# A change to a kernel

A Trainium2 kernel in Tile. Each change is traced through the code before it is run; then its result is given, and at the end why.

## The inputs

From the reference program:

~~~python
D_MODEL = 1024
BATCH = 1
SEQ = 1024
DEPTH = 2
DEC_BATCH = 8
DEC_SEQ = 8
PAST_LEN = 8192
PAGE_SIZE = 128
N_MIXERS = 2
N_A = (DEPTH + 1) // 2
N_B = DEPTH // 2
CONV_A = 3
CONV_B = 31
D_FF = ((8 * D_MODEL // 3 + 255) // 256) * 256
PLE_DIM = 256
RMS_EPS = 1e-6
LN_EPS = 1e-5
kernel_name = "hybrid_shortconv_conformer_decoder_step"
_first_inputs = setup_inputs
_narrow_inputs = setup_inputs
_drawn_inputs = setup_inputs
def setup_inputs(seed: int = 0) -> dict:
    key = jax.random.key(seed)
    ks = iter(jax.random.split(key, 40))
    f32 = jnp.float32
    D = D_MODEL
    def nrm(shape, scale):
        return jax.random.normal(next(ks), shape, f32) * scale
    def gain(shape):
        return 1.0 + nrm(shape, 0.01)
    return {
        "x_prompt": nrm((BATCH, SEQ, D), 1.0),
        "x_sample": nrm((DEC_BATCH, DEC_SEQ, D), 1.0),
        "p_prompt": nrm((DEPTH, BATCH, SEQ, PLE_DIM), 1.0),
        "p_sample": nrm((DEPTH, DEC_BATCH, DEC_SEQ, PLE_DIM), 1.0),
        "state_conv_a": nrm((N_A, DEC_BATCH, CONV_A - 1, D), 1.0),
        "state_conv_b": nrm((N_B, DEC_BATCH, CONV_B - 1, D), 0.5),
        "g_mix": gain((DEPTH, D)),
        "g_ffn": gain((DEPTH, D)),
        "g_ple": gain((DEPTH, D)),
        "g_final": gain((D,)),
        "a_w_in": nrm((N_A, D, 3 * D), D ** -0.5),
        "a_conv": nrm((N_A, CONV_A, D), CONV_A ** -0.5),
        "a_w_out": nrm((N_A, D, D), D ** -0.5),
        "b_w_pw1": nrm((N_B, D, 2 * D), D ** -0.5),
        "b_b_pw1": nrm((N_B, 2 * D), 0.01),
        "b_conv": nrm((N_B, CONV_B, D), CONV_B ** -0.5),
        "b_b_conv": nrm((N_B, D), 0.01),
        "b_ln_g": gain((N_B, D)),
        "b_ln_b": nrm((N_B, D), 0.01),
        "b_w_pw2": nrm((N_B, D, D), D ** -0.5),
        "b_b_pw2": nrm((N_B, D), 0.01),
        "ffn_w_gu": nrm((DEPTH, D, 2 * D_FF), D ** -0.5),
        "ffn_w_down": nrm((DEPTH, D_FF, D), D_FF ** -0.5),
        "ple_w_gate": nrm((DEPTH, D, D), D ** -0.5),
        "ple_w_proj": nrm((DEPTH, PLE_DIM, D), PLE_DIM ** -0.5),
    }
def setup_inputs(seed=0):
    import zlib
    import numpy as np
    out = dict(_first_inputs(seed))
    spreads = {}
    factors = {}
    for name, (base, spread) in spreads.items():
        noise = np.random.default_rng([zlib.crc32(name.encode()), seed]).standard_normal(out[name].shape)
        drawn = base * np.exp(spread * noise) if base else spread * noise
        out[name] = __import__('jax').numpy.asarray(drawn.astype(out[name].dtype))
    for name, factor in factors.items():
        out[name] = (out[name] * factor).astype(out[name].dtype)
    return out
def setup_inputs(seed=0):
    out = dict(_narrow_inputs(seed))
    wider = {'g_mix': 3.67,
     'g_ffn': 8.83,
     'g_ple': 12.0,
     'g_final': 6.4,
     'b_b_pw1': 5.84,
     'b_b_conv': 8.81,
     'b_ln_g': 12.0,
     'b_ln_b': 12.0,
     'b_b_pw2': 11.21}
    for name, times in wider.items():
        mean = out[name].mean()
        out[name] = (mean + times * (out[name] - mean)).astype(out[name].dtype)
    return out
def setup_inputs(seed=0):
    import zlib
    import numpy as np
    out = dict(_drawn_inputs(seed))
    spreads = {}
    factors = {'g_ple': 2.738}
    for name, (base, spread) in spreads.items():
        noise = np.random.default_rng([zlib.crc32(name.encode()), seed]).standard_normal(out[name].shape)
        drawn = base * np.exp(spread * noise) if base else spread * noise
        out[name] = __import__('jax').numpy.asarray(drawn.astype(out[name].dtype))
    for name, factor in factors.items():
        out[name] = (out[name] * factor).astype(out[name].dtype)
    return out
~~~

## The kernel

This version passes the check below. Parts that the changes do not touch are left out, as marked.

~~~python
from collections import deque
from contextlib import ExitStack
import math
import numpy as np
import concourse.bacc as bacc
import concourse.bass as bass
import concourse.tile as tile
from concourse import mybir
from concourse._compat import with_exitstack
from concourse.bass_utils import run_bass_kernel_spmd
F32 = mybir.dt.float32
F32R = mybir.dt.float32r
# ... lines 13 to 15 left out
P = 128
D = 1024
KD = D // P
# ... lines 19 to 22 left out
SEQ = 1024
NS = 8
LS = 8
T = SEQ + NS * LS
CA = 3
CB = 31
HALF = 512
TB = T - HALF
RMS_EPS = 1e-6
LN_EPS = 1e-5
POOL_TAPS = 7
# ... lines 34 to 36 left out
for _name, _n in (
    ("g_mix", 2 * KD), ("g_ffn", 2 * KD), ("g_ple", 2 * KD), ("g_final", KD),
# ... lines 39 to 44 left out
LA = CA - 1
LB = CB - 1
UA0_COLS = LA + SEQ + NS * (LA + LS)
SMP_A = LA + SEQ
UA_COLS = LB + HALF
UB_COLS = LB + HALF + NS * (LB + LS)
SMP_B = LB + HALF
# ... lines 52 to 57 stand in the diff
WH = KH * P
N_MIX = 4 * KD
N_UNITS_0 = N_MIX + 3 * KF
N_PLE = KD + KP
N_PW1 = 2 * KD
N_UNITS_1 = KD + 3 * KF + KD
N_UNITS = N_UNITS_0 + N_PLE + N_PW1 + KP + N_UNITS_1
class Group:
    def __init__(self, off, n, chunks, base, width):
        self.off, self.n, self.chunks, self.base, self.width = off, n, chunks, base, width
GJ = Group(0, T, [(0, 288), (288, 512), (800, 288)], 224, 1536)
GA = Group(0, HALF, [(0, HALF)], 0, 512)
GB = Group(HALF, TB, [(0, TB // 2), (TB // 2, TB // 2)], HALF - TB // 2, 1024)
GS = Group(0, T, [(0, TH // 2), (TH // 2, TH // 2)], HALF - TH // 2, 1024)
GB1 = Group(HALF, 320, [(0, 320)], 0, 512)
GB2 = Group(HALF + 320, TB - 320, [(0, TB - 320)], 0, 512)
def hidden_order(split):
    starts = np.cumsum([0] + split).tolist()
    ops = [("up", i) for i in range(split[0])]
    for b, n in enumerate(split):
        nxt = range(starts[b + 1], starts[b + 2]) if b + 1 < len(split) else range(0)
        if len(nxt):
            ops.append(("up", nxt[0]))
        ops.append(("down", b, starts[b], n))
        ops += [("up", i) for i in nxt[1:]]
# ... lines 83 to 92 left out
        self.engine, self.fixed, self.column, self.at = engine, fixed, column, 0.0
# ... lines 94 to 101 left out
        self.at = max(self.at, other.at)
# ... lines 103 to 109 left out
class Net:
    RAW, RING = 2, 3
    FIRST = slice(0, 2 * P), slice(2 * P, KD * P)
    def __init__(self, ctx, tc, xT, wall, pT, sa, sb, vecs, yT, sa_p, sa_s, sb_p, sb_s):
# ... lines 114 to 119 left out
        rest = list(range(N_UNITS - N_UNITS_1, N_UNITS))
        pw1 = middle[-N_PW1:]
        self.order = first + middle + middle[:-N_PW1] + proj[:1] + pw1 + proj[1:] + 2 * rest + rest[-KD:]
        self.raw, self.hi, self.lo = {}, {}, {}
# ... lines 124 to 126 left out
        self.pairs, self.cell = {}, {}
        self.to_stage = deque((u, i) for u in dict.fromkeys(self.order[len(first):]) for i in range(2))
        self.staged, self.staging, self.stage_raw = {}, None, deque()
        self.stage_slots, self.stage_at, self.stage_ends = None, 0.0, False
        self.bg = deque()
        self.spare = []
        self.slots = deque(["w"] * self.RING)
        self.shift_late = True
        self.sums_split = True
        self.lanes = [deque(), deque()]
        self.lane_cost = [0.0, HALF_TILE]
        self.pe_later = []
    def wtile(self, name, slot, dtype=F32):
        return self.pw.tile([P, KD * P], dtype, name=name, tag=f"w{slot}", bufs=1)
# ... lines 141 to 162 left out
    def prep_first(self, piece):
        nc = self.nc
        for u in range(2):
            if piece == 0:
                self.hi[u], self.lo[u] = self.wpair()
            c = self.FIRST[piece]
            nc.scalar.activation(self.hi[u][:, c], self.raw[u][:, c], AF.Copy)
            (nc.gpsimd if piece else nc.vector).tensor_tensor(
                self.lo[u][:, c], self.raw[u][:, c], self.hi[u][:, c].bitcast(F32), ALU.subtract)
        self.n_prep = 2
    def prep_to(self, n):
        nc = self.nc
        while self.n_prep < min(n, self.limit):
            u = self.n_prep
            self.fetch_to(u + 1)
            raw = self.raw.pop(u)
            kind = self.slots[0]
            self.slots.rotate(-1)
            if kind == "w":
                hi, lo = self.wpair()
            else:
                hi, lo = (
# ... lines 185 to 187 left out
            nc.scalar.activation(hi, raw, AF.Copy)
            if self.order[u] in self.staged:
                nc.sync.dma_start(lo.bitcast(F32), self.staged[self.order[u]])
            else:
                nc.gpsimd.wait(nc.scalar)
                nc.gpsimd.tensor_tensor(lo, raw, hi.bitcast(F32), ALU.subtract)
            self.hi[u], self.lo[u] = hi, lo
            self.n_prep += 1
            self.fetch_to(u + 1 + self.RAW + len(self.spare))
            self.hi.pop(u - len(self.slots), None)
            self.lo.pop(u - len(self.slots), None)
    def stage(self, flush=False):
        nc = self.nc
        if self.stage_slots is None or not flush and nc.tensor.at < self.stage_at:
            return
        self.stage_at = max(self.stage_at + self.STAGE_EVERY, nc.tensor.at - self.STAGE_EVERY / 2)
# ... lines 204 to 206 left out
        if done is not None:
            (u, i), lo = done
            if u not in self.staged:
                self.staged[u] = self.pd.tile([P, KD * P], F32, name=f"dlo{u}")
            nc.scalar.dma_start(self.staged[u][:, i * WH:(i + 1) * WH], lo)
        fetch = self.to_stage and not self.stage_ends
        if self.stage_raw and (len(self.stage_raw) == len(raws) - 2 or not fetch):
# ... lines 214 to 216 left out
            nc.scalar.activation(hi, raw, AF.Copy)
            nc.gpsimd.wait(nc.scalar)
            nc.gpsimd.tensor_tensor(raw.bitcast(F32R), raw, hi.bitcast(F32), ALU.subtract)
            self.staging = u, raw
        if fetch:
# ... lines 222 to 225 left out
            self.stage_raw.append(((u, i), raw))
    def stage_with(self, his=None, raws=None):
# ... lines 228 to 230 left out
        self.stage_slots, self.stage_at = his and (deque(his), deque(raws)), self.nc.tensor.at
        self.stage_ends = False
    def stage_tiles(self, pool, a, b):
        return [lambda name, dtype, i=i: pool.tile([P, WH], dtype, name=name, tag=f"s{i}", bufs=1) for i in range(a, b)]
    ORDER = "A11", "S2", "S3", "S1", "S4", "A12", "A22"
    ORDER_0 = "A11", "A12", "S2", "S3", "S1", "S4", "A22"
    def pair_fetch(self, i):
        raw = [self.wtile("wraw", k) for k in range(2)]
        self.pairs[i] = {
            n: t[:, c * WH:(c + 1) * WH] for t, n, c in zip(
                (raw[0], raw[0], raw[1], raw[1]), ("A11", "A12", "A21", "A22"), (0, 1, 0, 1))}
        for k, t in enumerate(raw):
            self.nc.sync.dma_start(t, self.wall[N_MIX + 2 * i + k])
    def pair_sums(self, i):
        nc = self.nc
        p = self.pairs[i]
        s = self.pws.tile([P, 4, WH], F32, name="ws", tag="s", bufs=1)
        for k in range(4):
            p[f"S{k + 1}"] = s[:, k]
        for d, a, b, op in ("S1", "A21", "A22", ALU.add), ("S2", "S1", "A11", ALU.subtract), (
                "S4", "A12", "S2", ALU.subtract), ("S3", "A11", "A21", ALU.subtract):
            nc.vector.tensor_tensor(p[d], p[a], p[b], op)
    def pair_cell(self, i, name):
        nc = self.nc
        pool, tag = self.ring[0]
        self.ring.rotate(-1)
        w = pool.tile([P, 2, WH], F32R, name="w7", tag=tag, bufs=1)
        src = self.pairs[i][name]
        nc.scalar.activation(w[:, 0], src, AF.Copy)
# ... lines 260 to 267 stand in the diff
                        ps[:, GS.base + c:GS.base + c + n], w[:, h, k * P:(k + 1) * P], x[:, part, c:c + n],
                        start=(k == 0 and i == 0), stop=(k == len(xs) - 1 and i == 2),
                    )
            self.stage()
    def block(self, g, ps, blk, x, first, last):
        u, s = divmod(blk, KD)
        whi = self.hi[u][:, s * P:(s + 1) * P]
        wlo = self.lo[u][:, s * P:(s + 1) * P]
        for i, (w, part) in enumerate(((whi, 0), (whi, 1), (wlo, 0))):
            for c, n in g.chunks:
                self.nc.tensor.matmul(
                    ps[:, g.base + c:g.base + c + n], w,
                    x[part][:, c:c + n] if isinstance(x, tuple) else x[:, part, c:c + n],
                    start=(first and i == 0), stop=(last and i == 2),
                )
    def psum(self, g):
        return self.pps.tile([P, max(g.width, self.PSW)], F32, name="ps", tag="ps")
    def item(self, g, rhs, mid=()):
        ps = self.psum(g)
        for k, x in enumerate(rhs):
            self.prep_to(self.blk // KD + len(self.slots))
            self.block(g, ps, self.blk, x, k == 0, k == len(rhs) - 1)
            self.blk += 1
            self.stage()
            for at, f in mid:
                if at == k:
                    f()
        self.nc.vector.wait(self.nc.tensor)
        return ps[:, g.base:g.base + g.n]
    def pair(self, g, rhs):
        ps = [self.psum(g) for _ in range(2)]
        self.prep_to(self.blk // KD + len(self.slots))
        for k, x in enumerate(rhs):
# ... lines 301 to 303 left out
        return [p[:, g.base:g.base + g.n] for p in ps]
# ... lines 305 to 313 left out
        live = [i for i in range(2) if self.lanes[i]]
# ... lines 315 to 324 left out
    def after(self, ahead=None):
        self.later()
        nc = self.nc
        while ahead is not None and max(
                nc.vector.at - ahead, nc.gpsimd.at - ahead - self.POOL_AHEAD) < nc.tensor.at:
            step = self.next_bg()
            if step is None:
                break
            step[1]()
    def drain(self):
        while True:
            step = self.next_bg()
            if step is not None:
                step[1]()
            elif self.pe_later:
# ... lines 340 to 342 left out
    def vec(self, name, j, n=1):
        c = _V[name] + j * n
        return self.v[:, c:c + n]
    def split(self, dst, src, scale=None):
        nc = self.nc
        nc.scalar.activation(dst[:, 0], src, AF.Copy, scale=1.0 if scale is None else scale)
        if scale is None:
            nc.vector.tensor_tensor(dst[:, 1], src, dst[:, 0].bitcast(F32), ALU.subtract)
        else:
            nc.vector.scalar_tensor_tensor(
                dst[:, 1], src, scale, dst[:, 0].bitcast(F32), ALU.mult, ALU.subtract)
    def tmp(self, g, name="t"):
        return self.pt.tile([P, self.TW], F32, name=name, tag="t")[:, :g.n]
    def hs(self, g, j):
        return self.h[j][:, g.off:g.off + g.n]
    def norm_split(self, g, j, gain, by_pool=False):
        if self.pYA is not None and g is GA:
            y = self.pYA.tile([P, 2, HALF], F32R, name="hna", tag="YA")
        else:
            y = self.pY.tile([P, 2, self.YW], F32R, name="hn", tag="Y")[:, :, :g.n]
        if by_pool:
            t = self.tmp(g, "hg")
            self.nc.scalar.activation(y[:, 0], self.hs(g, j), AF.Copy, scale=gain)
            self.nc.scalar.activation(t, self.hs(g, j), AF.Copy, scale=gain)
            self.nc.gpsimd.tensor_tensor(y[:, 1], t, y[:, 0].bitcast(F32), ALU.subtract)
        else:
            self.split(y, self.hs(g, j), gain)
        return y
    def norm_stat(self, g, j, eng=None):
        nc = self.nc
        eng = eng or nc.gpsimd
        acc = self.sqacc[:, g.off:g.off + g.n]
        if j == 0:
            nc.scalar.activation(acc, self.hs(g, j), AF.Square)
        else:
            sq = self.tmp(g, "sq")
            nc.scalar.activation(sq, self.hs(g, j), AF.Square)
            eng.tensor_tensor(acc, acc, sq, ALU.add)
    def halves(self, g, src):
        if not self.sums_split:
            return [src]
        hi, lo = (
            self.pt.tile([P, self.TW], F32R, name=n, tag="t")[:, :g.n] for n in ("sh", "sl"))
        self.nc.scalar.activation(hi, src, AF.Copy)
        self.nc.vector.tensor_tensor(lo, src, hi.bitcast(F32), ALU.subtract)
        return hi, lo
    def ones_mm(self, ps, parts, c):
        for i, x in enumerate(parts):
            w = self.ones if len(parts) == 1 else self.ones_r
            self.nc.tensor.matmul(ps, w, x[:, c], start=(i == 0), stop=(i == len(parts) - 1))
    def rsqrt(self, v, out, g):
        nc = self.nc
        e = self.tmp(g, "nt")
# ... lines 396 to 398 left out
        nc.vector.scalar_tensor_tensor(out, e, 1.5, out, ALU.add, ALU.mult)
    def sum_p(self, g, parts, use):
        for i, (c, n) in enumerate(g.chunks):
            if not self.PSW:
                ps = self.pps.tile([P, 512], F32, name="st", tag=f"m{i % 2}", bufs=1)[:, :n]
            else:
                ps = self.pps.tile([P, self.PSW], F32, name="ps", tag="ps")[:, :n]
            self.ones_mm(ps, parts, slice(c, c + n))
            use(ps, slice(c, c + n))
    def rms(self, g, begin, end):
# ... lines 409 to 411 left out
        def two():
            v = self.sqacc if g is GJ else self.tmp(g, "nv")
            self.sum_p(g, self.parts, lambda ps, c: nc.vector.tensor_scalar(
                v[:, c], ps, 1.0 / D, RMS_EPS, ALU.mult, ALU.add))
            self.rsqrt(v, self.rg(g), g)
        return (begin, one), (end, two)
    def rg(self, g):
        return self.r[:, g.off:g.off + g.n]
    def add_h(self, g, j, ps, bias=None):
        h = self.hs(g, j)
        if bias is None:
            self.nc.vector.tensor_tensor(h, ps, h, ALU.add)
        else:
            self.nc.vector.scalar_tensor_tensor(h, ps, bias, h, ALU.add, ALU.add)
    def mixer_a(self, y):
        nc = self.nc
        g = GJ
        r = self.rg(g)
        self.r2 = self.pu0.tile([P, T], F32, name="r2", bufs=1)
        acts = {}
        def up(f):
            u = self.pu0.tile([P, UA0_COLS], F32, name="u0", tag="u0")
# ... lines 434 to 446 stand in the diff
                psb = self.item(g, y, self.rms(g, 1, 4))
                b = self.tmp(g)
                nc.scalar.activation(b, psb, AF.Copy)
                psb = b
                nc.vector.tensor_tensor(self.r2, r, r, ALU.mult)
            for o, i in ((u[:, LA:LA + SEQ], self.r2[:, :SEQ]), (usm[:, :, LA:], smp(self.r2[:, SEQ:]))):
                nc.gpsimd.tensor_tensor(o, o, i, ALU.mult)
            nc.sync.dma_start(self.sa_p[f], u[:, SEQ:SEQ + LA])
            nc.sync.dma_start(smp(self.sa_s[f]), usm[:, :, LS:])
            w = self.vec("a_conv", f, CA)
            q = self.tmp(g)
            for k in reversed(range(CA)):
                for o, i in ((q[:, :SEQ], u[:, k:k + SEQ]), (smp(q[:, SEQ:]), usm[:, :, k:k + LS])):
                    if k == CA - 1:
                        nc.scalar.activation(o, i, AF.Copy, scale=w[:, k:k + 1])
                    else:
                        nc.vector.scalar_tensor_tensor(o, i, w[:, k:k + 1], o, ALU.mult, ALU.add)
            nc.gpsimd.tensor_tensor(q, q, r, ALU.mult)
            if f:
                psb = self.item(g, y)
            nc.vector.tensor_tensor(q, psb, q, ALU.mult)
            a = self.pX.tile([P, 2, T], F32R, name="act", tag="X")
            self.split(a, q)
            acts[f] = a
        self.hidden(g, MIX_SPLIT, up, acts, js=MIX_J, last=self.mixer_end)
    def mixer_end(self, i, ps):
# ... lines 473 to 517 stand in the diff
            if op[0] == "up":
                up(op[1])
                continue
            _, b, k0, n = op
            for i, j in enumerate(js):
                ps = self.item(g, [acts[k0 + i] for i in range(n)])
                if last and b == len(split) - 1:
                    last(i, ps)
                    continue
                self.add_h(g, j, ps)
                if b == len(split) - 1:
                    out.append(self.norm_split(g, j, self.vec(gain, layer * KD + j)))
                    self.norm_stat(g, j)
                self.after(bg)
        return out
    def ffn0_up(self, early):
        nc = self.nc
        g, lo, up = GJ, slice(0, TH), slice(TH, T)
        r = self.rg(g)
        self.parts = [self.pt.tile([P, T], F32R, name=n, tag="t") for n in ("sh", "sl")]
        def halves():
            nc.scalar.activation(self.parts[0], self.sqacc, AF.Copy)
            nc.vector.tensor_tensor(self.parts[1], self.sqacc, self.parts[0].bitcast(F32), ALU.subtract)
        (_, _), (_, factors) = self.rms(g, 0, 0)
        for f in range(KF):
# ... lines 543 to 546 left out
            t, s = self.tmp(g), self.tmp(g, "s")
            def go(a, b):
                ps = self.psum(GS)
                self.product(ps, self.cell.pop((f, a)), [self.right[b, k] for k in range(KH)])
                return ps[:, GS.base:GS.base + TH]
            def add(d, a, b):
                nc.vector.tensor_tensor(d, a, b, ALU.add)
            def next_weights(m):
# ... lines 555 to 571 stand in the diff
                halves()
            next_weights(1)
            add(s[:, lo], go("S3", "T3"), t[:, up])
            next_weights(2)
            q = go("S1", "T1")
            if f == 0:
                factors()
            add(t[:, up], q, t[:, up])
            add(s[:, up], q, s[:, lo])
# ... lines 581 to 583 left out
            add(t[:, up], go("S4", "B22"), t[:, up])
            next_weights(4)
            if f:
                add(t[:, lo], go("A12", "B21"), t[:, lo])
# ... lines 588 to 590 left out
            nc.vector.tensor_tensor(s[:, up], s[:, up], r[:, up], ALU.mult)
            add(s[:, lo], go("A22", "T4"), s[:, lo])
            next_weights(6)
            nc.vector.tensor_tensor(s[:, lo], s[:, lo], r[:, lo], ALU.mult)
            nc.vector.tensor_tensor(t, t, s, ALU.mult)
            self.ad[f] = self.pd.tile([P, T], F32, name=f"ad{f}")
            nc.sync.dma_start(self.ad[f], t)
    def act_load(self, queue):
        f = len(self.acts)
        low, high = (pool.tile([P, T], F32R, name="act", tag=tag, bufs=1) for pool, tag in self.places.popleft())
        t = self.tmp(GJ, "ta")
        queue.dma_start(t, self.ad[f])
        self.acts.append((high, low))
        return t
    def act_split(self, f, t):
        high, low = self.acts[f]
        self.nc.scalar.activation(high, t, AF.Copy)
        self.nc.vector.tensor_tensor(low, t, high.bitcast(F32), ALU.subtract)
    def ffn0_down(self, swap):
        nc = self.nc
        g = GJ
        out, at = {GA: [], GB: []}, 0
# ... lines 613 to 620 stand in the diff
                self.add_h(g, j, self.item(g, self.acts[at:at + n]))
                if loads:
                    self.act_split(*loads.pop(0))
                if not last:
                    continue
                if j == 0:
                    swap()
                for q in out:
                    out[q].append(self.norm_split(q, j, self.vec("g_ple", j)))
                self.norm_stat(g, j)
            at += n
        return out[GA], out[GB]
    def ffn(self, g, layer, y, bg=None):
# ... lines 634 to 636 left out
        def up(f):
            t = self.tmp(g)
# ... lines 639 to 643 left out
            psg = self.item(g, y)
            if f == 0:
                psu = self.item(g, y, self.rms(g, *self.RMS_AT[g]))
                gate(psg)
            else:
                gate(psg)
                psu = self.item(g, y)
            nc.vector.tensor_tensor(t, psu, t, ALU.mult)
            a = self.pX.tile([P, 2, self.TW], F32R, name="act", tag="X")[:, :, :g.n]
            nc.scalar.activation(a[:, 0], t, AF.Copy)
            nc.vector.tensor_tensor(a[:, 1], t, a[:, 0].bitcast(F32), ALU.subtract)
            self.after(bg)
            acts[f] = a
        return self.hidden(g, FFN_SPLIT, up, acts, layer, "g_ple", bg)
    def load_p(self, g, layer):
        raw = [self.tmp(g, "praw") for _ in range(KP)]
# ... lines 660 to 662 left out
    def split_p(self, g, raw, pool):
        p = [pool.tile([P, 2, self.TW], F32R, name="p", tag="X")[:, :, :g.n] for _ in range(KP)]
        for k in range(KP):
            self.split(p[k], raw[k])
        return p
    def gate(self, g, ps):
        t = self.tmp(g)
# ... lines 670 to 672 left out
    def ple0(self, g, y, pool, by_pool, mids, bg=None, late=False):
# ... lines 674 to 676 left out
        norm = lambda j: out.append(self.norm_split(g, j, self.vec("g_mix", KD + j), j in by_pool))
        def proj(j, ps):
            nc.vector.tensor_tensor(t[j], ps, t[j], ALU.mult)
            nc.vector.tensor_tensor(self.hs(g, j), self.hs(g, j), t.pop(j), ALU.add)
            if j == KD - 1 and not late:
                norm(j)
            self.norm_stat(g, j)
        held = None
        for op, j in ple_order():
            if op == "gate":
                ps = self.item(g, y, mids.get(j, ()))
# ... lines 688 to 699 left out
            else:
                ps = self.item(g, p)
# ... lines 702 to 707 left out
    def proj1(self, p, items, bg, each=lambda i: None):
        nc = self.nc
        first, tiles = self.blk, sorted({j for j, _ in items})
        for j in tiles:
            self.pp[j] = self.pd.tile([P, T], F32, name=f"pp{j}")
        for i, (j, g) in enumerate(items):
            self.blk = first + KP * (j - tiles[0])
            ps = self.item(g, p[g])
            t = self.tmp(g)
            if g is GA:
                nc.vector.tensor_copy(t, ps)
            else:
                nc.scalar.activation(t, ps, AF.Copy)
# ... lines 721 to 723 left out
    def ple1(self, g, y, mids, bg=None, hold=0, last=False):
        nc = self.nc
        def load(j):
            if g is not GA:
                return self.plb[j][:, g.off - HALF:g.off - HALF + g.n]
            t = self.ppl.tile([P, TB], F32, name="pl", tag="pl", bufs=4)[:, :g.n]
            nc.sync.dma_start(t, self.pp[j][:, g.off:g.off + g.n])
            return t
        def add(j, t):
            nc.vector.tensor_tensor(t, t, pl.pop(j), ALU.mult)
            nc.vector.tensor_tensor(self.hs(g, j), self.hs(g, j), t, ALU.add)
            if not last or j < KD - 1:
                self.norm_stat(g, j)
            else:
                self.last_sq = self.tmp(g, "sq")
                nc.scalar.activation(self.last_sq, self.hs(g, j), AF.Square)
            if last:
                nc.scalar.activation(self.hs(g, j), self.hs(g, j), AF.Copy, scale=self.vec("g_final", j))
        pl = {j: load(j) for j in range(2)}
        held, gated = [], []
# ... lines 744 to 794 left out
    def conv(self, g, j, done=None):
# ... lines 796 to 804 left out
        rest = list(range(1 + POOL_TAPS, CB))
# ... lines 806 to 855 left out
    def ln_stats(self, g, j):
        nc = self.nc
        z = self.z(g, j)
        if j == 0:
            self.s1, self.s2, self.c = (
                self.pc.tile([P, TB], F32, name=n, tag=n, bufs=1)[:, :g.n] for n in ("s1", "s2", "c"))
# ... lines 862 to 864 left out
            def mean():
                self.shift_late = False
                self.sum_p(g, self.zparts, lambda ps, c: nc.scalar.activation(self.c[:, c], ps, AF.Copy, scale=1.0 / P))
                nc.gpsimd.tensor_tensor(z, z, self.c, ALU.subtract)
                nc.scalar.activation(self.s2, z, AF.Square)
                nc.scalar.activation(self.s1, z, AF.Copy)
            self.pe_later += [[1, begin], [2, mean]]
            return
        sq = self.tmp(g, "sq")
        nc.scalar.activation(sq, z, AF.Square)
        nc.gpsimd.tensor_tensor(self.s1, self.s1, z, ALU.add)
        nc.gpsimd.tensor_tensor(self.s2, self.s2, sq, ALU.add)
    def ln_factors(self, g, then):
        nc = self.nc
        mu = self.mu = self.pc.tile([P, TB], F32, name="mu", tag="c", bufs=1)[:, :g.n]
        rs = self.rs = self.pc.tile([P, TB], F32, name="rs", tag="rs", bufs=1)[:, :g.n]
# ... lines 881 to 886 left out
        def two():
            v, e = self.tmp(g, "nv"), self.tmp(g, "nm")
            nc.vector.tensor_tensor(e, mu, mu, ALU.mult)
            self.sum_p(g, self.parts_2, lambda ps, c: nc.vector.scalar_tensor_tensor(
                v[:, c], ps, 1.0 / D, e[:, c], ALU.mult, ALU.subtract))
            nc.vector.tensor_scalar(v, v, LN_EPS, None, ALU.add)
            self.rsqrt(v, rs, g)
            then()
        self.pe_later += [[1, halves_1], [2, one], [2, halves_2], [3, two]]
    def ln_apply(self, g, tiles, out, cost=0.7, by_pool=True):
        nc = self.nc
        def scale(j, pool, tag):
            z = self.z(g, j)
            (nc.gpsimd if by_pool else nc.vector).tensor_tensor(z, z, self.mu, ALU.subtract)
            nc.vector.tensor_tensor(z, z, self.rs, ALU.mult)
        def act(j, pool, tag):
            z = self.z(g, j)
            nc.scalar.activation(
                z, z, AF.Silu, scale=self.vec("b_ln_g", j), bias=self.vec("b_ln_b", j))
            out[j] = pool.tile([P, 2, TB], F32R, name="cact", tag=tag)[:, :, :g.n]
            nc.scalar.activation(out[j][:, 0], z, AF.Copy)
        def low(j, pool, tag):
            nc.vector.tensor_tensor(out[j][:, 1], self.z(g, j), out[j][:, 0].bitcast(F32), ALU.subtract)
        for i in range(len(tiles) + 2):
            for lag, c, f in ((0, cost, scale), (1, 0.1, act), (2, 0.7, low)):
                if 0 <= i - lag < len(tiles):
                    self.bg.append((c, lambda f=f, t=tiles[i - lag]: f(*t)))
    def pw2(self, g, act, bg=None, mid=()):
        x = [act[j] for j in range(KD)]
        y = []
        for j in range(KD):
            self.add_h(g, j, self.item(g, x, mid if j == 1 else ()), self.vec("b_b_pw2", j))
            y.append(self.norm_split(g, j, self.vec("g_ffn", KD + j)))
            self.norm_stat(g, j)
            self.after(bg)
        return y
    def final(self, g, j):
        h = self.hs(g, j)
        self.nc.vector.scalar_tensor_tensor(
            h, h, self.vec("g_final", j), self.rg(g), ALU.mult, ALU.mult)
        self.nc.sync.dma_start(self.yT[j][:, g.off:g.off + g.n], h)
    def finish(self, g):
        nc = self.nc
        v, r = self.tmp(g, "nv"), self.rg(g)
        nc.scalar.activation(v[:, 0:1], self.ones[:, 0:1], AF.Abs_reciprocal_sqrt)
        ps = self.psum(GB)[:, :g.n]
        nc.tensor.matmul(ps, self.ones, self.sqacc[:, g.off:g.off + g.n], start=True, stop=False)
        nc.tensor.matmul(ps, self.ones, self.last_sq, start=False, stop=True)
        nc.vector.tensor_scalar(v, ps, 1.0 / D, RMS_EPS, ALU.mult, ALU.add)
# ... lines 936 to 940 left out
    def run(self):
        nc, tc, ctx = self.nc, self.tc, self.ctx
        def pool(name, c=ctx, side="left", space=None, bufs=1):
            kw = {} if space is None else {"space": space}
            return c.enter_context(tc.tile_pool(name=name, bufs=bufs, side=side, reuse_waits="tile", **kw))
# ... lines 946 to 950 left out
        self.pw = pool("w")
        pst = pool("stat")
        self.r = pst.tile([P, T], F32, name="r")
        self.sqacc = pst.tile([P, T], F32, name="sqacc")
# ... lines 955 to 957 left out
        g0 = slice(_V["g_mix"], _V["g_mix"] + KD)
        nc.sync.dma_start(self.v[:, g0], self.vecs[:, g0])
        for j in range(KD):
            self.h[j] = ph.tile([P, T], F32, name=f"h{j}", tag=f"h{j}")
# ... lines 962 to 968 left out
        c_x, c_y, c_t, c_u, c_ps, c_st, c_y2 = (ExitStack() for _ in range(7))
        self.TW = self.YW = T
        self.PSW = 0
        self.pYA = None
        self.pd = pool("dram", space=bass.MemoryType.DRAM)
        self.pps = pool("ps_j", c_ps, space=PSUM, bufs=2)
        self.pY = pool("y_j", c_y, side="right", bufs=KD)
# ... lines 976 to 982 stand in the diff
        warm = self.pps.tile([P, 512], F32, name="st", tag="m0", bufs=1)[:, :P]
        for _ in range(self.WARM):
            nc.tensor.matmul(warm, self.ones, self.ones, start=True, stop=True)
        y = []
        for j in range(KD):
            y.append(self.norm_split(GJ, j, self.vec("g_mix", j)))
            if j < 2:
# ... lines 990 to 992 left out
            if j >= self.LAG:
                self.norm_stat(GJ, j - self.LAG, nc.vector)
        for j in range(KD - self.LAG, KD):
            self.norm_stat(GJ, j, nc.vector)
        def last_down():
# ... lines 998 to 1001 left out
            py = pool("y_16", c_y, side="right")
            py2 = pool("y_6", c_y2, side="right")
            self.cells = {}
            free = [(py, f"y{i}") for i in range(2 * KD)]
            for k in range(KH - 1):
                for n in ("B11", "T1"):
                    self.cells[n, k] = py2, f"z{len(self.cells)}"
            for k in range(KH - 1):
                for n in ("B21", "T2", "B22", "T3", "T4"):
                    self.cells[n, k] = free.pop(0)
# ... lines 1012 to 1027 stand in the diff
        self.pps = pool("ps_s", c_ps, space=PSUM, bufs=4)
# ... lines 1029 to 1034 stand in the diff
        self.places = deque(places[i % len(places)] for i in range(KF - DOWN_0[-1]))
        self.acts = []
        def early():
            self.n_raw = self.n_prep = N_MIX + 2 * KF
            self.blk = self.n_raw * KD
            self.limit = len(self.order)
            self.n_conv += 2
            self.fetch_to(self.n_raw + self.RAW)
            t = [self.act_load(nc.sync) for _ in range(DOWN_0[0])]
            self.prep_to(self.n_raw - self.RAW + 1)
            for f in range(DOWN_0[0]):
# ... lines 1046 to 1052 stand in the diff
        c_st.close()
        c_x.close()
        c_ps.close()
        c_ps = ExitStack()
        self.pps = pool("ps_d", c_ps, space=PSUM, bufs=2)
        self.PSW = 0
        px = pool("x_d", c_x)
        self.places += [[(px, f"x{2 * i}"), (px, f"x{2 * i + 1}")] for i in range(DOWN_0[-1])]
        at = [
            lambda name, dtype, i=i: py.tile([P, T], dtype, name=name, tag=f"y{i}", bufs=1)[:, :WH]
# ... lines 1063 to 1065 left out
        def swap():
# ... lines 1067 to 1071 left out
            self.pY = pool("y", side="right", bufs=KD)
            self.pYA = pool("y_a", c_ya, side="right", bufs=KD)
        ya, yb = self.ffn0_down(swap)
# ... lines 1075 to 1084 left out
        self.pt = pool("t", bufs=self.T_BUFS)
        self.pps = pool("ps_a0", c_ps, space=PSUM, bufs=6)
        self.PSW = GA.width
        ya = self.ple0(GA, ya, pool("p", c_p, bufs=2), (6,), {
# ... lines 1089 to 1095 left out
        self.pw1(GA, ya, self.BG_PW1A, lambda: self.ln_factors(GA, apply_a))
# ... lines 1097 to 1100 left out
        self.pX = pool("x", side="right", bufs=4)
        self.pps = pool("ps_b0", c_ps, space=PSUM, bufs=3)
# ... lines 1103 to 1106 left out
        def split(g):
            p[g] = self.split_p(g, raw[g], self.pX)
        yb, norm = self.ple0(GB, yb, self.pX, self.NORMS_POOL, {
            self.P_GATE: [(0, lambda: load(GA))], self.P_GATE + 1: [(4, lambda: split(GA))]}, self.BG_PLE, True)
        load(GB)
        self.pe_later.append([self.P_LATER, lambda: split(GB)])
        lower, upper = range(KD // 2), range(KD // 2, KD)
        at = np.cumsum([0] + self.NORMS_B).tolist()
# ... lines 1115 to 1117 left out
        self.pw1(GB, yb, self.BG_PW1B)
# ... lines 1119 to 1125 left out
        self.pps = pool("ps_a", c_ps, space=PSUM, bufs=5)
# ... lines 1127 to 1143 left out
        self.pps = pool("ps_b", space=PSUM, bufs=4)
        self.PSW = GB.width
        def finals(g, begin, end):
            def queue():
                for j in range(KD):
                    self.bg.append((0.7, lambda j=j: self.final(g, j)))
# ... lines 1150 to 1153 left out
        for j in range(KD):
            self.pe_later.append([6 + 2 * j, lambda j=j: nc.sync.dma_start(self.plb[j], self.pp[j][:, HALF:])])
        self.spare = [f"x{j}" for j in range(4, KD - 2)]
        self.slots.extendleft(["x", "x"])
        y = self.ffn(GB, 1, y, self.BG_B)
        self.ple1(GB1, [t[:, :, :GB1.n] for t in y], {1: self.rms(GB, 0, 4)}, hold=self.HOLD)
        one, two, three = finals(GB1, 3, 3)
        self.ple1(GB2, [t[:, :, GB1.n:] for t in y], {1: [one], 2: [two, three]}, bg=1.5, last=True)
        self.drain()
        self.finish(GB2)
# ... lines 1164 to 1170 stand in the diff
    RB_GATE = 4
    HOLD = 1
    POOL_AHEAD = 0.0
    NORMS = 7
    BG_PW1A = 4.0
    BG_PLE = 4.0
    BG_PW1B = 4.5
    P_GATE = 4
    NORMS_B = [0, 1, 1, 1, 1, 1, 2, 1]
    NORMS_POOL = (6,)
# ... lines 1181 to 1192 left out
_OUTS = {
    "yT": (KD, P, T), "sa_p": (KD, P, LA), "sa_s": (KD, P, NS * LA),
    "sb_p": (KD, P, LB), "sb_s": (KD, P, NS * LB),
}
def _blocks(w):
    k, m = w.shape
    return w.reshape(k // P, P, m // P, P).transpose(0, 2, 1, 3)
def _layout(i):
    f = {k: np.asarray(v) for k, v in i.items()}
    units = []
    def hidden(ups, down, split):
        for op in hidden_order(split):
            if op[0] == "up":
                for w, m in ups:
# ... lines 1207 to 1213 stand in the diff
    gate = [_blocks(w) for w in f["ple_w_gate"]]
    proj = [_blocks(w) for w in f["ple_w_proj"]]
    w_in = _blocks(f["a_w_in"][0])
    hidden([(w_in, KD), (w_in, 2 * KD), (w_in, 0)], _blocks(f["a_w_out"][0])[:, MIX_J], MIX_SPLIT)
    gu, down = _blocks(f["ffn_w_gu"][0]), _blocks(f["ffn_w_down"][0])
# ... lines 1219 to 1225 stand in the diff
    for j in range(KD):
        units += [w1[:, KD + j], w1[:, j]]
    units += [proj[1][:, j] for j in range(KD)]
    w2 = _blocks(f["b_w_pw2"][0])
    for j in range(KD):
        units.append(w2[:, j])
    ffn(1)
    units += [gate[1][:, j] for j in range(KD)]
    wall = np.concatenate(units, 0).reshape(N_UNITS, KD, P, P).transpose(0, 2, 1, 3).reshape(N_UNITS, P, KD * P)
    def tokens(prompt, sample):
        x = np.concatenate([prompt.reshape(SEQ, -1), sample.reshape(NS * LS, -1)], 0)
        return np.ascontiguousarray(x.T).reshape(-1, P, T)
    def state(s, n):
        pad = np.concatenate([s, np.zeros((NS, LS, D), s.dtype)], 1)
        return np.ascontiguousarray(pad.transpose(2, 0, 1)).reshape(KD, P, NS * (n + LS))
    def cols(v):
        return v.reshape(-1, P).T
    def taps(w):
        return w.reshape(-1, KD, P).transpose(2, 1, 0).reshape(P, -1)
    vecs = np.concatenate([
        cols(f["g_mix"]), cols(f["g_ffn"]), cols(f["g_ple"]), cols(f["g_final"]),
# ... lines 1247 to 1256 left out
def kernel(**inputs):
# ... lines 1258 to 1264 left out
    y = np.ascontiguousarray(r["yT"].reshape(D, T).T)
    def state(s, n):
        return np.ascontiguousarray(s.reshape(D, -1, n).transpose(1, 2, 0))[None]
    return (
        y[:SEQ].reshape(1, SEQ, D), y[SEQ:].reshape(NS, LS, D),
        state(r["sa_p"], LA), state(r["sa_s"], LA), state(r["sb_p"], LB), state(r["sb_s"], LB),
    )
~~~

## The check

Each version is built for the chip and then run in the instruction-level simulator with its race detector on. The run must end, and the outputs must be finite and agree with the reference within bounds. A version can fail by a data race, a semaphore race, a deadlock, NaN or inf, wrong values, a read of memory that it has not written, or a refusal by the build. The simulator fills memory that was never written with NaN and refuses most reads of bytes that still belong to an earlier tile. Tile gives a tile its slot at its first write; tiles of one tag take their slots in the order in which the code first writes them, while other ready work may be reordered; a deadlock over slots is found when the kernel is built.

## Change 1, to the kernel above

~~~diff
--- before.py
+++ after.py
@@ -52,6 +52,7 @@
 FFN_SPLIT = [3, 2, 2, 3, 3, 3, 3, 3]
 MIX_SPLIT = [2, 2, 4]
 MIX_J = [0, 4, 1, 5, 2, 6, 3, 7]
+DOWN_J = [3, 7, 1, 2, 4, 5, 0, 6]
 DOWN_0 = [2, 4, 4, 4, 4, 4]
 TH = T // 2
 KH = KD // 2
@@ -260,8 +261,9 @@
         (nc.gpsimd if name[0] == "A" else nc.vector).tensor_tensor(
             w[:, 1], src, w[:, 0].bitcast(F32), ALU.subtract)
         self.cell[i, name] = w
-    def product(self, ps, w, xs):
-        for k, x in enumerate(xs):
+    def product(self, ps, w, xs, ks=range(KD // 2)):
+        for k in ks:
+            x = xs[k]
             for i, (h, part) in enumerate(((0, 0), (0, 1), (1, 0))):
                 for c, n in GS.chunks:
                     self.nc.tensor.matmul(
@@ -434,13 +436,14 @@
             nc.gpsimd.memset(u[:, 0:LA], 0.0)
             nc.sync.dma_start(u[:, SMP_A:], self.sa[f])
             usm = smp(u[:, SMP_A:])
+            t = self.tmp(g)
             if f == 0:
                 psc, psh = self.pair(g, y)
-            else:
-                psc, psh = self.item(g, y), self.item(g, y)
+                nc.scalar.activation(t, psc, AF.Copy)
+            else:
+                nc.scalar.activation(t, self.item(g, y), AF.Copy)
                 self.stage_ends = f == KD - 1
-            t = self.tmp(g)
-            nc.scalar.activation(t, psc, AF.Copy)
+                psh = self.item(g, y)
             nc.vector.tensor_tensor(u[:, LA:LA + SEQ], psh[:, :SEQ], t[:, :SEQ], ALU.mult)
             nc.vector.tensor_tensor(usm[:, :, LA:], smp(psh[:, SEQ:]), smp(t[:, SEQ:]), ALU.mult)
             if f == 0:
@@ -473,45 +476,66 @@
         g, j = GJ, MIX_J[i]
         if i == 0:
             self.at_end[0]()
+        if i == KD - 2:
+            self.at_end[1]()
         if i == KD - 1:
-            self.at_end[1]()
+            self.at_end[2]()
         self.add_h(g, j, ps)
-        if self.rest:
-            self.rest.pop()()
         self.hd[j] = self.pd.tile([P, T], F32, name=f"hd{j}")
         self.nc.sync.dma_start(self.hd[j], self.h[j])
+        k = j - KH
+        if i == KD - 1:
+            self.op_first(k)
+            self.at_end[3](0)
+            self.op_sums(k)
+            self.norm_stat(g, j)
+            self.op_part("T2", k)
+            self.at_end[3](1)
+            self.op_part("T3", k - 1)
+            self.op_part("T3", k)
+            self.at_end[3](2)
+            for n in ("T1", "B22", "T4"):
+                for m in (k - 1, k):
+                    self.op_part(n, m)
+            return
         if i % 2:
-            self.operands(j - KH)
-        if i == KD - 1:
-            self.rest.pop()()
-        self.norm_stat(g, j, self.nc.vector)
+            self.op_first(k)
+        elif i:
+            self.op_sums(k + KH - 1)
+            self.op_part("T2", k + KH - 1)
+            if i < KD - 2:
+                for n in ("T3", "T1", "B22", "T4"):
+                    self.op_part(n, k + KH - 1)
+        self.norm_stat(g, j)
         if i == KD - 3:
             self.pair_fetch(0)
-    def operands(self, k):
-        nc = self.nc
-        ha, hb = self.h[k], self.h[k + KH]
-        ga, gb = (self.vec("g_ffn", j) for j in (k, k + KH))
+    def op_put(self, name, k, src, scale=None):
+        pool, tag = self.cells[name, k]
+        x = self.right[name, k] = pool.tile([P, 2, TH], F32R, name="y7", tag=tag, bufs=1)
+        self.split(x, src, scale)
+    def op_first(self, k):
+        ya, yb = self.sums[k] = self.tmp(GJ, "ya"), self.tmp(GJ, "yb")
+        for name, y, j in ("B11", ya, k), ("B21", yb, k + KH):
+            gain = self.vec("g_ffn", j)
+            self.op_put(name, k, self.h[j][:, :TH], gain)
+            self.nc.scalar.activation(y, self.h[j], AF.Copy, scale=gain)
+    def op_sums(self, k):
+        ya, yb = self.sums[k]
         lo, up = slice(0, TH), slice(TH, T)
-        def put(name, src, scale=None):
-            pool, tag = self.cells[name, k]
-            x = self.right[name, k] = pool.tile([P, 2, TH], F32R, name="y7", tag=tag, bufs=1)
-            self.split(x, src, scale)
-        ya, yb = self.tmp(GJ, "ya"), self.tmp(GJ, "yb")
-        put("B11", ha[:, lo], ga)
-        nc.scalar.activation(ya, ha, AF.Copy, scale=ga)
-        put("B21", hb[:, lo], gb)
-        nc.vector.tensor_tensor(ya[:, lo], ya[:, up], ya[:, lo], ALU.subtract)
-        nc.scalar.activation(yb, hb, AF.Copy, scale=gb)
-        def rest():
-            nc.vector.tensor_tensor(ya[:, up], yb[:, up], ya[:, up], ALU.subtract)
-            nc.vector.tensor_tensor(yb[:, up], yb[:, up], ya[:, lo], ALU.subtract)
-            put("T2", yb[:, up])
-            put("T3", ya[:, up])
-            nc.vector.tensor_tensor(yb[:, lo], yb[:, lo], yb[:, up], ALU.subtract)
-            put("T1", ya[:, lo])
-            put("B22", hb[:, up], gb)
-            put("T4", yb[:, lo])
-        self.rest.append(rest)
+        sub = lambda d, a, b: self.nc.vector.tensor_tensor(d, a, b, ALU.subtract)
+        sub(ya[:, lo], ya[:, up], ya[:, lo])
+        sub(ya[:, up], yb[:, up], ya[:, up])
+        sub(yb[:, up], yb[:, up], ya[:, lo])
+    def op_part(self, name, k):
+        ya, yb = self.sums[k]
+        lo, up = slice(0, TH), slice(TH, T)
+        if name == "B22":
+            self.op_put(name, k, self.h[k + KH][:, up], self.vec("g_ffn", k + KH))
+            return
+        if name == "T4":
+            self.nc.vector.tensor_tensor(yb[:, lo], yb[:, lo], yb[:, up], ALU.subtract)
+        y, c = {"T1": (ya, lo), "T2": (yb, up), "T3": (ya, up), "T4": (yb, lo)}[name]
+        self.op_put(name, k, y[:, c])
     def hidden(self, g, split, up, acts, layer=0, gain=None, bg=None, js=range(KD), last=None):
         out = []
         for op in hidden_order(split):
@@ -555,17 +579,24 @@
                 i = f + 1
                 if i == KF:
                     return
-                m -= 1 if f else 2
+                m -= 2 if f < 2 else 1
                 if m == 0:
                     self.pair_sums(i)
                 for n in {1: self.ORDER[:3], 2: self.ORDER[3:5], 3: self.ORDER[5:6], 4: self.ORDER[6:]}.get(m, ()):
                     self.pair_cell(i, n)
                 if m == 4 and i + 1 < KF:
                     self.pair_fetch(i + 1)
-            nc.scalar.activation(t[:, lo], go("A11", "B11"), AF.Copy)
             if f == 0:
-                nc.scalar.activation(t[:, up], t[:, lo], AF.Copy)
-                add(t[:, lo], go("A12", "B21"), t[:, lo])
+                two = [(self.psum(GS), self.cell.pop((f, a)), [self.right[b, k] for k in range(KH)]) for a, b in (
+                    ("A11", "B11"), ("A12", "B21"))]
+                for ks in (range(KH - 1), range(KH - 1, KH)):
+                    for ps, w, x in two:
+                        self.product(ps, w, x, ks)
+                for c in lo, up:
+                    nc.scalar.activation(t[:, c], two[0][0][:, GS.base:GS.base + TH], AF.Copy)
+                add(t[:, lo], two[1][0][:, GS.base:GS.base + TH], t[:, lo])
+            else:
+                nc.scalar.activation(t[:, lo], go("A11", "B11"), AF.Copy)
             next_weights(0)
             add(t[:, up], go("S2", "T2"), t[:, lo] if f else t[:, up])
             if f == 0:
@@ -613,8 +644,9 @@
         for b, n in enumerate(DOWN_0):
             last = b == len(DOWN_0) - 1
             loads = []
-            for j in range(KD):
-                if not last and j < DOWN_0[b + 1]:
+            for i in range(KD):
+                j = i if b else DOWN_J[i]
+                if not last and i < DOWN_0[b + 1]:
                     loads.append((len(self.acts), self.act_load(nc.scalar)))
                 if b == len(DOWN_0) - 2 and j == KD - 3:
                     self.stage_ends = True
@@ -976,7 +1008,7 @@
         self.pt = pool("t_j", c_t, bufs=4)
         self.pX = pool("x_j", c_x, bufs=4)
         self.pu0 = pool("u0", c_u, bufs=2)
-        self.hd, self.ad, self.right, self.rest = {}, {}, {}, []
+        self.hd, self.ad, self.right, self.sums = {}, {}, {}, {}
         p = pool("stage_m", c_st)
         self.stage_with(self.stage_tiles(p, 0, 2), self.stage_tiles(p, 2, 6))
         self.stage_at = self.STAGE_FROM
@@ -1012,16 +1044,26 @@
             self.cells["B11", KH - 1] = free.pop(0)
             for n, j in ("B21", 0), ("T1", 4), ("T2", 1), ("B22", 5), ("T3", 2), ("T4", 6):
                 self.cells[n, KH - 1] = ph, f"h{j}"
+        def before_last():
+            self.ring = deque([(self.pw, f"w{i}") for i in (4, 7, 2, 5, 3, 6)])
+            self.pair_cell(0, "A11")
+            self.pair_cell(0, "A12")
         def last_item():
             c_x.close()
             self.pws = pool("w2", c_x)
-            self.ring = deque([(self.pw, f"w{i}") for i in (4, 7, 2, 5, 3, 6)] + [(self.pws, f"c{i}") for i in range(4)])
-            self.pair_cell(0, "A11")
-            self.pair_cell(0, "A12")
-            self.pair_sums(0)
-            for n in self.ORDER_0[2:]:
-                self.pair_cell(0, n)
-        self.at_end = last_down, last_item
+            self.ring = deque([(self.pw, f"w{i}") for i in (2, 5, 3, 6)] + [
+                (self.pws, f"c{i}") for i in range(4)] + [(self.pw, f"w{i}") for i in (4, 7)])
+        def sums(i):
+            if i == 0:
+                self.pair_sums(0)
+                self.pair_cell(0, "S2")
+            elif i == 1:
+                self.pair_cell(0, "S3")
+                self.pair_cell(0, "S1")
+            else:
+                self.pair_cell(0, "S4")
+                self.pair_cell(0, "A22")
+        self.at_end = last_down, before_last, last_item, sums
         self.mixer_a(y)
         c_ps.close()
         c_ps = ExitStack()
@@ -1029,6 +1071,7 @@
         self.PSW = GS.width
         p = pool("stage_u", c_st)
         self.stage_with(self.stage_tiles(p, 0, 1), self.stage_tiles(p, 1, 5))
+        self.stage_at += self.STAGE_LATE
         py, py2 = self.cells["T2", 0][0], self.cells["B11", 0][0]
         places = [[(py2, f"z{2 * i}"), (py2, f"z{2 * i + 1}")] for i in range(3)]
         places += [[(py, f"y{2 * i}"), (py, f"y{2 * i + 1}")] for i in range(5)]
@@ -1046,7 +1089,7 @@
                 self.act_split(f, t[f])
             for j in range(KD):
                 self.h[j] = ph.tile([P, T], F32, name=f"h{j}", tag=f"h{j}")
-            for j in 3, 7, 1, 2, 4, 5, 0, 6:
+            for j in DOWN_J:
                 nc.sync.dma_start(self.h[j], self.hd[j])
         self.ffn0_up(early)
         self.stage_with()
@@ -1164,7 +1207,8 @@
     RMS_AT = {GJ: (0, 2), GA: (3, 6), GB: (1, 4)}
     T_BUFS = 5
     COST_B = 1.6
-    STAGE_EVERY = 3.9
+    STAGE_EVERY = 3.75
+    STAGE_LATE = 25.0
     STAGE_FROM = 30.0
     LAG = 3
     WARM = 12
@@ -1207,7 +1251,7 @@
                     units.append(w[:, m + op[1]])
             else:
                 _, _, k0, n = op
-                units.append(down[k0:k0 + n].transpose(1, 0, 2, 3).reshape(-1, P, P))
+                units.append(down[k0:k0 + n][:, range(KD) if k0 else DOWN_J].transpose(1, 0, 2, 3).reshape(-1, P, P))
     def ffn(layer):
         gu = _blocks(f["ffn_w_gu"][layer])
         hidden([(gu, 0), (gu, KF)], _blocks(f["ffn_w_down"][layer]), FFN_SPLIT)
@@ -1219,7 +1263,7 @@
     for i in range(KF):
         units += [gu[:, i], gu[:, KF + i]]
     for k0, n in zip(np.cumsum([0] + DOWN_0), DOWN_0):
-        units.append(down[k0:k0 + n].transpose(1, 0, 2, 3).reshape(-1, P, P))
+        units.append(down[k0:k0 + n][:, range(KD) if k0 else DOWN_J].transpose(1, 0, 2, 3).reshape(-1, P, P))
     for op, j in ple_order():
         units.append((gate if op == "gate" else proj)[0][:, j])
     w1 = _blocks(f["b_w_pw1"][0])
~~~

### Trace

1. Hunks in order:
   - `DOWN_J` is a new constant.
   - `product` takes `ks`.
   - `mixer_a` moves `t = self.tmp(g)` and drains `psc` before the second item (two-deep tag "ps").
   - `mixer_end` and `operands` become `op_first`, `op_sums`, `op_part`, `op_put`, over tag "t" (bufs=4) and the `y7` cells.
   - `ffn0_up` interleaves the A11 and A12 products and shifts `next_weights`.
   - `ffn0_down` iterates `DOWN_J` for b = 0.
   - `self.sums` replaces `self.rest`.
   - `last_item` is split into `before_last`, `last_item` and `sums(i)`, with a new ring order.
   - `STAGE_LATE` is added and `early` uses `DOWN_J`.
   - In `_layout`, two `units.append` lines gain `[:, range(KD) if k0 else DOWN_J]`: one in `hidden`, one in the layer-0 down loop.

2. `product`: `KD // 2` is 4 and `xs` has `KH` = 4 entries. In `ffn0_up`, `ks` is 0..2 and then 3. Each PSUM tile gets `start` at k=0, i=0 and `stop` at k=3, i=2. Chunks are 272 columns each, with base 512-272 = 240, so they cover 240..512 and 512..784, one bank each. The two interleaved groups sit in different PSUM tiles. A `first_mm` clears only its own bank, so neither group loses its sums. `ps_s` has 4 bufs and two are open here; this fits.

3. `two[0]` is read by ScalarE into `t[:, lo]` and `t[:, up]`; then `add(t[:, lo], two[1]..., t[:, lo])` runs. The old code gave the same values: up = A11·B11, lo = A11·B11 + A12·B21. VectorE takes one PSUM input only, which is legal.

4. `mixer_a`, f ≥ 1: the first `item` is still the c block and the second the h block, so weight order is unchanged. `psc` is released earlier, which eases the two PSUM slots. For f = 0, `psc, psh = self.pair(g, y)` stays.

5. `mixer_end` by hand, with `MIX_J` = 0,4,1,5,2,6,3,7. i=1: j=4, k=0, `op_first(0)`. i=2: j=1, k=-3, so k+KH-1 = 0 and sums and all parts of 0 run. i=3 and 4 serve operand 1. i=5: `op_first(2)`. i=6: j=3, k=-1, so index 2: sums and T2 only, since 6 < 6 is false. i=7: k=3, `op_first(3)`, sums, T2(3), T3(2), T3(3), then T1, B22, T4 for 2 and 3. Every part of every k is put once. The arithmetic matches the old: ya.lo = up-lo, ya.up = yb.up-ya.up, yb.up = yb.up-ya.lo, and T4 = yb.lo-yb.up in place.

6. Do overwritten h slots still have readers? T2(3) takes h1 and T3(3) takes h2, whose `op_first` and statistics came earlier. T4(3) takes h6, last read by B22(2). The loop `for n in ("T1", "B22", "T4")` puts B22(2) before T4(3). T1(3) takes h4 and B22(3) takes h5, read at i=2 and i=4. B21(3) takes h0, read at i=1. h3 and h7 are not reused here. These overwrites follow their readers.

7. Do the four "t" slots suffice? At i=7, ya2, yb2, ya3 and yb3 are live when `self.norm_stat(g, j)` asks for `sq`, a fifth tile. ya2 is freed by T3(2) and T1(2), written later in code. These need neither `sq` nor any "t" tile first written after it, and their cells are in the py pool. Ready work may be scheduled ahead of the blocked first write of `sq`. No cycle is visible: T3(2) and T1(2) → ya2 released → `sq`. This depends on the scheduler's reordering, so a build deadlock keeps some probability.

8. Ring: `before_last` writes A11 to w4 and A12 to w7 at i=6, with item 7 still to read unit 31 (items 6 and 7 use blocks 24..31). Whether unit 31 lies in another pair is set by `wpair`, in left-out lines. The old ring listed w4 and w7 first too, but this stays undecided. Afterwards S2, S3, S1, S4 go to w2, w5, w3, w6 and A22 to c0. Pair 1 takes c1, c2, c3 for A11, S2, S3, then w4 and w7 for S1 and S4, after pair 0's A11 and A12 products. No cell is overwritten before its products in the printed order.

9. `ffn0_down` and its units: for b=0 the kernel uses `j = i if b else DOWN_J[i]`, and the host's loop with k0=0 lays columns in `DOWN_J` order. For k0 > 0 both use natural order. These agree, and `range(KD)` is a valid numpy index.

10. The `_layout.hidden` line: who else uses it? Two callers: `hidden([(w_in, KD), ...], _blocks(f["a_w_out"][0])[:, MIX_J], MIX_SPLIT)` and `ffn(1)` through `FFN_SPLIT`. `hidden_order` gives batch 0 as `("down", 0, 0, n)`, so k0 = 0 and the `DOWN_J` branch is taken for both.

11. Kernel side for layer 1: `return self.hidden(g, FFN_SPLIT, up, acts, layer, "g_ple", bg)` leaves `js=range(KD)`. The loop `for i, j in enumerate(js)` takes blocks by the running `self.blk` and calls `self.add_h(g, j, ps)`. In batch 0 (3 hidden blocks), item i=0 multiplies weights of output tile DOWN_J[0] = 3 and adds to h[0]; item 1 uses 7 and adds to h[1]; item 2 uses 1 and adds to h[2]; item 7 uses 6 and adds to h[7]. None matches: for i=0..7 the columns are 3,7,1,2,4,5,0,6. Batches with k0 > 0 remain correct.

12. Mixer: `down` is already permuted by `MIX_J`, then by `DOWN_J` for k0 = 0. Item 0 of batch 0 holds column MIX_J[3] = 5 and is added to h[MIX_J[0]] = h[0]. Item 4 holds MIX_J[4] and is right; the others are misplaced. Batch 0 covers 2 of 8 contraction blocks, so a quarter of the mixer's products land in wrong output tiles. No printed line reorders the items or corrects the sums.

13. Effect: shapes and sizes are unchanged, so the build, races and semaphores see nothing. Weights are ordinary finite numbers of the same scale. The residual is wrong by order-one terms from the mixer on, so `yT` and the conv b states are far from the reference.

14. Weighing: the permutation fault in `_layout.hidden` is certain on every schedule. The fifth "t" slot (step 7) and the w4/w7 reuse (step 8) are only possible faults, which would show in the build. The forecast is finite but wrong outputs.

Verdict before the run: it gives wrong values (chance of passing: 3 in 100).

### Result

The version deadlocked.

~~~text
DeadlockException: Deadlock detected!
Tile sq_3564 (needed by I-3565, InstActivation from kernel.py::100) is waiting for a slot of tag 't' of pool 't_j' (bufs=4); all of that tag's slots are held by ya_3427, ya_3543, yb_3428, yb_3544.
Tile wraw_3618 (needed by I-3620, InstDMACopy from kernel.py::244) is waiting for a slot of tag 'w1' of pool 'w' (bufs=1); all of that tag's slots are held by wraw_3441.
If the tiles on a line above must be live at the same time, raise bufs= for their tag or give some of them another tag.
  line 1306, in kernel: with tile.TileContext(nc) as tc:
~~~

## Trying a fix

Tag 't' of pool 't_j' has four slots. At i=7, ya_3427 and yb_3428 belong to operand 2, ya_3543 and yb_3544 to operand 3, and sq_3564 comes from the new early `self.norm_stat(g, j)`. ya of operand 2 is read until T1(2), yb until T4(2), both written later. Step 7 counted this but trusted later ScalarE copies to pass the blocked Square; likely they queued behind it. A22's copy comes later too, so wraw_3441 keeps 'w1' from wraw_3618. The statistic must follow the parts, as it followed `self.rest.pop()()` before; it reads h7, which no cell reuses, and a fifth slot costs space. Steps 10 to 12 also hold: `DOWN_J` in `_layout.hidden` misorders the mixer and layer-1 weights, so that line returns to natural order.

~~~diff
--- before.py
+++ after.py
@@ -489,5 +489,4 @@
             self.at_end[3](0)
             self.op_sums(k)
-            self.norm_stat(g, j)
             self.op_part("T2", k)
             self.at_end[3](1)
@@ -498,4 +497,5 @@
                 for m in (k - 1, k):
                     self.op_part(n, m)
+            self.norm_stat(g, j)
             return
         if i % 2:
@@ -1252,5 +1252,5 @@
             else:
                 _, _, k0, n = op
-                units.append(down[k0:k0 + n][:, range(KD) if k0 else DOWN_J].transpose(1, 0, 2, 3).reshape(-1, P, P))
+                units.append(down[k0:k0 + n].transpose(1, 0, 2, 3).reshape(-1, P, P))
     def ffn(layer):
         gu = _blocks(f["ffn_w_gu"][layer])
~~~

Every reader of the four ya and yb tiles now precedes `sq`, so its slot no longer depends on later code, and `sqacc` is still complete before `halves()`. The host order again matches `js` in the mixer and layer 1, while the layer-0 down loop keeps `DOWN_J` on both sides. The remaining risk is a second slot or memory fault in `ffn0_up` or the rings, partly in left-out lines, which the first deadlock hid. Chance of passing: 82 in 100.

The patched version passed the check.

The run confirms that the two edits together cure the fault for the check; no run tested either alone, and the patched version was not run on a chip. The last Square gives up its early place. "The statistic must follow the parts" is too strong: T1(2) already frees the first slot. "Steps 10 to 12 also hold" is false for "None matches", "the others are misplaced" and "a quarter". That the copies queued behind the Square was a guess.

## Why change 1 failed

The deciding rule, from the message and the code: where every slot of a tag is held, a new tile should not count on readers written after its own first write to free one if they have to queue behind that write, as on the same engine when it keeps the written order, since the scheduler cannot then run them first. At i=6 the guard `if i < KD - 2` (6 < 6) holds back T3, T1, B22 and T4 of operand 2, so two tiles are carried into the last item. Before the change `self.rest.pop()()` ran ahead of the statistic at items 2, 4, 6 and 7, so the last item carried in no ya or yb tile and its own pair was read before `sq`.

The host layout has a second rule: a permutation of weight columns must be matched by the kernel's loop over output tiles. Of the loops that use these weights, only the layer-0 down loop walks `DOWN_J`; `_layout.hidden` serves loops over `MIX_J` and `range(KD)`. Its plain line protected both before the change. This fault was read from the code and never shown by a run of its own.

On a chip. The build stops while the instructions are being ordered, so no program exists and nothing reaches a chip.

The trace in hindsight. Step 7 found the exact five tiles, then closed them with "No cycle is visible", assuming that T3 and T1 could overtake a blocked `sq`. Both start with a ScalarE copy written after `sq`'s ScalarE activation. In the old code every last reader of `ya` and `yb` preceded that `sq` at the last item; that contrast was printed. Step 7 also placed both cells in the py pool: T3(2) is there, but T1(2) is in py2, by the loop `for n in ("B11", "T1")`. This slip does not change the outcome. Step 14 ranked a value fault first, although a build deadlock is met before any value exists.

By the code the `_layout.hidden` fault of steps 10 to 12 is real. Step 11's "None matches" is false: `DOWN_J` has 4 at index 4 and 5 at index 5. Step 12 likewise missed item 5, so six of eight items in two of eight contraction blocks, 3/16 of the products, were misplaced, not a quarter.

To carry over. When a change postpones the last readers of pooled tiles, count the tag's live tiles at each new first write; if every slot is held and the releasing reads are written later and have to queue behind that write, as on the same engine when it keeps the written order, forecast a slot deadlock and rank it before any wrong values.
